# A change to a kernel

A Trainium2 kernel in raw Bass. Each change is traced through the code before it is run; then its result is given, and at the end why.

## The inputs

From the reference program:

~~~python
D_MODEL = 1024
BATCH = 1
SEQ = 256
DEPTH = 2
D_MIX = D_MODEL
HG_HEADS = 4
HG_DK = 64
HG_DV = 64
HG_QK = HG_HEADS * HG_DK
HG_W = HG_HEADS * HG_DV
GD_HEADS = 4
GD_DK = 128
GD_DV = 128
GD_QK = GD_HEADS * GD_DK
GD_W = GD_HEADS * GD_DV
RG_W = D_MIX - HG_W - GD_W
RG_BLOCKS = 4
RG_BD = RG_W // RG_BLOCKS
RG_C = 8.0
CONV_W = 4
D_FF = 2816
CHUNK = 64
EPS = 1e-6
SPLIT_SIZES = (HG_QK, HG_QK, HG_W, HG_W, GD_QK, GD_QK, GD_W, GD_W, GD_HEADS, GD_HEADS, RG_W, RG_W)
SPLIT_POINTS = tuple(int(p) for p in np.cumsum(SPLIT_SIZES)[:-1])
N_IN = int(sum(SPLIT_SIZES))
DEPTH_2 = 1
PLE_DIM = 256
RET_HEADS = 4
RET_QK_DIM = 256
RET_V_DIM = 512
RET_CHUNK = 128
RET_ROPE_BASE = 10000.0
DIL_GROUPS = ((128, 1), (512, 4), (2048, 16))
DIL_SLOTS = 8
DIL_HEAD_DIM = 64
DIL_BLOCK = 128
ROPE_THETA = 500000.0
ROPE_DIM = DIL_HEAD_DIM // 4
D_FF_2 = 4 * D_MODEL
RET_QK_W = RET_HEADS * RET_QK_DIM
RET_V_W = RET_HEADS * RET_V_DIM
DIL_HEADS = len(DIL_GROUPS) * DIL_SLOTS
def setup_inputs(seed=0):
    out = dict(first_inputs(seed))
    for name, value in second_inputs(seed + 1).items():
        if name != "x":
            out[name + "_2"] = value
    return out
def setup_inputs(seed=0):
    import zlib
    import numpy as np
    out = dict(_drawn_inputs(seed))
    spreads = {}
    factors = {'hg_norm_w': 4.696,
     'gd_norm_w': 3.373,
     'rg_br': 6.645,
     'rg_bi': 4.56,
     'norm_ffn2': 3.65,
     'b_gate_2': 8.0,
     'g_post_mix_2': 4.082,
     'g_pre_mlp_2': 12.963,
     'g_post_mlp_2': 19.656,
     'g_pre_ple_2': 33.549,
     'b_ple_gate_2': 64.0,
     'g_post_ple_2': 25.806}
    for name, (base, spread) in spreads.items():
        noise = np.random.default_rng([zlib.crc32(name.encode()), seed]).standard_normal(out[name].shape)
        drawn = base * np.exp(spread * noise) if base else spread * noise
        out[name] = jnp.asarray(drawn.astype(out[name].dtype))
    for name, factor in factors.items():
        out[name] = (out[name] * factor).astype(out[name].dtype)
    return out
~~~

## The kernel

This version passes the check below. Parts that the changes do not touch are left out, as marked.

~~~python
from contextlib import ExitStack
import numpy as np
import concourse.bass as bass
from concourse import mybir
ALU = mybir.AluOpType
ACT = mybir.ActivationFunctionType
AX = mybir.AxisListType
F32 = mybir.dt.float32
F32R = mybir.dt.float32r
I32 = mybir.dt.int32
P = 128
T = 256
NT = T // P
D = 1024
KD = D // P
# ... lines 16 to 23 left out
HP = P // 2
# ... lines 25 to 27 left out
DIL_G, DIL_S, DIL_D = 3, 8, 64
DIL_HALF = DIL_D // 4 // 2
RAW_SLOTS, SPLIT_SLOTS, OP_SLOTS = 3, 2, 4
AHEAD = ("gd_ss", "spread", "rg_scan", "hg_prep")
EARLY = 2
# ... lines 33 to 52 left out
def shape_constants():
# ... lines 54 to 82 left out
    parts = []
# ... lines 84 to 89 left out
def build(nc, ap, out, stop_at=None):
    ctx = ExitStack()
    with ctx:
        def sb(name, shape, dt=F32):
            return ctx.enter_context(nc.sbuf_tensor(name, shape, dt))
        sems = {}
        def sem(name):
            if name not in sems:
                sems[name] = ctx.enter_context(nc.semaphore(name))
            return sems[name]
# ... lines 100 to 104 left out
        op_hi = sb("op_hi", [P, OP_SLOTS, 2 * T], F32R)
# ... lines 106 to 108 left out
        sq = sb("sq", [P, KD, T])
        act_t = sb("act_t", [P, 2, 2 * T])
        hid = sb("hid", [P, 2, 2 * T])
        rstd = sb("rstd", [P, T])
# ... lines 113 to 121 left out
        colb = ctx.enter_context(nc.psum_tensor("colb", [P, 3, 2 * T], F32))
        aux = ctx.enter_context(nc.psum_tensor("aux", [P, 2 * T], F32))
# ... lines 124 to 127 left out
        def c(name, i=0, n=1, rows=P):
            o = COL_AT[name] + i
            return cols[0:rows, o:o + n]
# ... lines 131 to 133 left out
        ident, ones, head_ones = k("ident", 0, P), one_row[:, :], k("head_ones", 0, P)
# ... lines 135 to 183 left out
        def gained_chunk(t, n_ops, b):
            return t[:, (n_ops + b) % OP_SLOTS, :].rearrange("p (a t) -> p a t", t=T)
# ... lines 186 to 225 left out
        def panel(src, kt, ncols, kind, xop, ready, **more):
            nonlocal n_col, n_act, n_dve, n_row
            r = dict(p=len(panels), src=src, kt=kt, nc=ncols, kind=kind, xop=xop, ready=ready, **more)
            if kind != "row" and early[0]:
                n_scaled[0] += 1
                r.update(xop=g_op(early[1]["ops"]), ready=[], gained=count["fill"] if early[0] == EARLY else None, scaled=n_scaled[0],
                         norm=count["norm"], fill=early[1], half=EARLY - early[0])
# ... lines 233 to 248 left out
        def wide(w, c0, ready, dst):
            nonlocal n_col, n_act
            for half in range(2):
                get = (lambda kk, half=half: u_op(4 * half + kk))
                r = dict(p=len(panels), src=w[:, 4 * half:4 * half + 4, c0:c0 + 2 * PC], kt=KD // 2, nc=2 * PC, kind="W",
                         xop=get, ready=ready, half=half, c=n_col, by="act", dst=dst)
# ... lines 255 to 264 left out
        def g_op(n_ops):
            def get(kk):
                return tuple(gained_chunk(t, n_ops, kk // 2)[:, kk % 2, :] for t in (op_hi, op_lo))
# ... lines 268 to 270 left out
        def fill(**more):
# ... lines 272 to 275 left out
        def norm_sum(src, next_="x_update", **more):
            count["norm"] += 1
            step("norm_sum", n=count["norm"], src=src, x=count["x"], group=count["group"], next=next_, fill=count["fill"], **more)
            return count["norm"]
        def pre_norm(gain, at):
            step("gained", gain=gain, at=at, n=count["fill"] + 1)
            n = norm_sum("x", "fill", gain=gain, at=at)
            f = fill(norm=n, gain=gain, at=at)
            return f
        def x_update(kind, **more):
            count["x"] += 1
            step("x_update", kind=kind, group=count["group"], **more)
            if kind in ("half", "whole"):
                acc_reader[0] = ("x_updated", 4 * count["x"])
# ... lines 290 to 296 left out
        def op_tiles(r):
            def get(kk):
                s = r["r"] % OP_SLOTS
                return op_hi[:, s, T * kk:T * kk + T], op_lo[:, s, T * kk:T * kk + T]
            return get
        def kpn(w):
            return w.rearrange("(k p) n -> p k n", p=P)
        def row_gemm_panel(w, i, r, first, last, base=None):
            if r is not None:
                ready = [("op_ready", r["r"] + 1)]
                r["panel"] = len(panels)
                get = op_tiles(r)
            else:
                ready = base[0]
                get = (lambda kk, i=i: base[1](2 * i + kk))
            if first and acc_reader[0]:
                ready = ready + [acc_reader[0]]
            panel(kpn(w)[:, 2 * i:2 * i + 2, :], 2, D, "row", get, ready, first=first, last=last)
            if last:
                count["group"] += 1
        def ffn(layer, gain, gate, up, down):
            f = pre_norm(gain, KD * layer)
            n = D_FF // PC
            todo = None
            for i in range(n):
                g = panel(kpn(gate)[:, :, i * PC:(i + 1) * PC], KD, PC, "A", u_op, [("u_ready", 4 * f)],
                          by="act", evac=("silu_h", len(ops)))
                if (layer, i, gain) == (0, 1, "norm_ffn1"):
                    step("setup")
                if (layer, i, gain) == (0, 2, "norm_ffn1"):
# ... lines 327 to 329 left out
                u = panel(kpn(up)[:, :, i * PC:(i + 1) * PC], KD, PC, "A", u_op, [], by="dve",
# ... lines 331 to 334 left out
                step("op_hi", r=r)
# ... lines 336 to 338 left out
            x_update("half")
        def mixer(l):
            f = pre_norm("norm_mix", KD * l)
            w = kpn(ap["w_in"][l])
            ready = [("u_ready", 4 * f)]
            def cp(c0, n, kind, evac, by="act"):
                return panel(w[:, :, c0:c0 + n], KD, n, kind, u_op, ready, by=by, evac=evac)["n"]
            def y_operand(i, ready):
                r = operand(u32[:, 2 * i:2 * i + 2, :].rearrange("p a b -> p (a b)"), [ready])
                step("op_hi", r=r)
# ... lines 349 to 385 left out
            for i in range(1, 7):
                step("gd_y", l=l, i=i)
                for half in range(2):
                    if n < 9 and (half == 0 or i <= 3):
                        step("hg_level", l=l, n=n, evac=e)
                        n += 1
                    if half == 0:
                        step("gd_z", l=l, i=i)
                    if n <= 9 and (half == 0 or i <= 3) and n + 2 < 8:
# ... lines 395 to 420 left out
        def second_block():
            n = norm_sum("x")
            x_update("final", norm=n)
# ... lines 424 to 427 left out
            ready = [("u_ready", 4 * f)]
            def cp(c0, kind, evac):
                return panel(w[:, :, c0:c0 + PC], KD, PC, kind, u_op, ready, by="act", evac=evac)["n"]
# ... lines 431 to 447 left out
            for h in range(RET_H):
# ... lines 449 to 456 left out
                for i in range(2):
                    r = operand(ry[h % 2][:, 2 * i:2 * i + 2, :].rearrange("p a b -> p (a b)"), [("ret_y_ready", h + 1)])
                    step("op_hi", r=r)
# ... lines 460 to 481 left out
            for i in range(4):
                r = panel(w[:, :, 10752 + i * PC:10752 + (i + 1) * PC], KD, PC, "A", u_op, [], by="act",
# ... lines 484 to 488 left out
            for i in range(2):
                r = operand(u32[:, 2 * i:2 * i + 2, :].rearrange("p a b -> p (a b)"), [("dil_ot", i + 1)])
                step("op_hi", r=r)
# ... lines 492 to 499 left out
            for i in range(4):
                e = cp(11776 + i * PC, "A", ("gate_bias", sga[:, 2 * i:2 * i + 2, :], "b_gate_2", KD + 2 * i, None))
                step("mixed", i=i, evac=e, dil_op=rs_dil)
                r = operand(u32[:, 2 * i:2 * i + 2, :].rearrange("p a b -> p (a b)"), [("mixed_ready", i + 1)])
                step("op_hi", r=r)
# ... lines 505 to 508 left out
            n = norm_sum("acc")
            x_update("post", norm=n, gain="g_post_mix_2")
# ... lines 511 to 515 left out
            for i in range(16):
                panel(kpn(ap["w_up_2"][0])[:, :, i * PC:(i + 1) * PC], KD, PC, "A", u_op,
                      [("u_ready", 4 * f)], by="act", evac=("relu", len(ops)))
                step("relu2", r=len(ops), evac=n_act)
                if i == 1:
                    step("op_hi", r=todo)
# ... lines 522 to 524 left out
                r = operand(hid[:, len(ops) % 2, :], [("hid_ready", i + 1)] + [("panel_used", len(panels) + 1)] * (i == 0))
                todo = r
                if i:
                    step("op_hi", r=r)
# ... lines 529 to 531 left out
            step("op_hi", r=p_op)
            step("op_lo", r=p_op)
            n = norm_sum("acc")
            x_update("post", norm=n, gain="g_post_mlp_2")
# ... lines 536 to 539 left out
            for i in range(4):
                e = panel(kpn(ap["w_ple_gate_2"][0])[:, :, i * PC:(i + 1) * PC], KD, PC, "A", u_op,
                          [("u_ready", 4 * f)], by="act",
                          evac=("gate_bias", gate_t[:, 2 * i:2 * i + 2, :], "b_ple_gate_2", 2 * i, None))["n"]
            step("ple", evac=e)
            n = norm_sum("gated")
            x_update("post_gated", norm=n, gain="g_post_ple_2")
        if stop_at in (None, "first", "mix2", "mlp2"):
            second_block()
        for i, (what, r) in enumerate(schedule):
            if what == "x_update":
                r["gained"] = next((w for w, _ in schedule[i + 1:] if w in ("gained", "norm_sum")), None) == "gained"
        n_x, n_panels = count["x"], len(panels)
        def split_view(t, r):
            return t[:, r["p"] % SPLIT_SLOTS, 0:r["kt"] * r["nc"]]
# ... lines 555 to 557 left out
        def bank_done(eng, r, b):
            if b < 3:
                eng.wait_ge(sem("acc_bank"), 3 * (r["group"] - 1) + b + 1)
            else:
                eng.wait_ge(sem("panel_used"), r["panel"])
# ... lines 563 to 587 left out
        def _(sp):
            for b in range(4):
                sp.dma_start(x[:, 2 * b:2 * b + 2, :], ap["x_t"][:, 2 * b:2 * b + 2, :]).then_inc(sem(f"x_loaded{b}"), 16)
                if b == 0:
                    sp.dma_start(cols[:, :], ap["columns"]).then_inc(sem("cols_loaded"), 16)
            for what, r in schedule:
                if what == "panel":
# ... lines 595 to 601 left out
                    dst = raw[:, p % RAW_SLOTS, 0:r["kt"] * r["nc"]].rearrange("p (k n) -> p k n", k=r["kt"])
                    sp.dma_start(dst, r["src"]).then_inc(sem(f"raw_loaded{p % RAW_SLOTS}"), 16)
            sp.wait_ge(sem("x_updated"), 4 * n_x)
# ... lines 605 to 607 left out
        def _(pool):
# ... lines 609 to 630 left out
            def ret_tables(r):
                pool.wait_ge(sem("x_updated"), 4 * 7)
# ... lines 633 to 641 left out
            def rope(r):
# ... lines 643 to 645 left out
                a, b = sq[:, 0:4, :], sq[:, 4:8, :]
# ... lines 647 to 666 left out
            def load_p(r):
                pool.wait_ge(sem("x_updated"), 4 * 8)
# ... lines 669 to 675 left out
        def _(pe):
            def mm(o, a, b, start=True, stop=True):
                return pe.matmul(o, a, b, start=start, stop=stop, skip_group_check=True)
            def gemm(r):
                p = r["p"]
                for name, v in r["ready"]:
                    if name != "u_ready":
                        pe.wait_ge(sem(name), v)
                u_ready = dict(r["ready"]).get("u_ready")
                if r["kind"] not in ("row", "W") and r["c"] >= 3:
                    col_bank_free(pe, r["c"] - 3)
                pe.wait_ge(sem("w_hi_ready"), p + 1)
                pe.wait_ge(sem("w_lo_ready"), p + 1)
                wh = split_view(w_hi, r).rearrange("p (k n) -> p k n", k=r["kt"])
                wl = split_view(w_lo, r).rearrange("p (k n) -> p k n", k=r["kt"])
                if r["kind"] == "row":
                    order = [(kk, m) for kk in range(r["kt"]) for m in range(KD)]
                    if r["last"]:
                        order = [(kk, m) for b in range(4) for kk in range(r["kt"]) for m in (2 * b, 2 * b + 1)]
                    for kk, m in order:
                        xh, xl = r["xop"](kk)
                        o = acc[:, T * m:T * m + T]
                        m_ = slice(P * m, P * m + P)
                        mm(o, wh[:, kk, m_], xh, r["first"] and kk == 0 and m % 2 == 0, False)
                        mm(o, wh[:, kk, m_], xl, False, False)
                        last = mm(o, wl[:, kk, m_], xh, False, r["last"] and kk == r["kt"] - 1)
                        if r["last"] and kk == r["kt"] - 1 and m % 2 and m < KD - 1:
                            last.then_inc(sem("acc_bank"), 1)
                elif r["kind"] == "W":
                    for m in range(NT):
                        if r["half"] == 0:
                            col_bank_free(pe, r["c"] + m - 3)
                        o = colb[:, (r["c"] + m) % 3, :]
                        m_ = slice(P * m, P * m + P)
                        for kk in range(r["kt"]):
                            xh, xl = r["xop"](kk)
                            mm(o, xh[:, m_], wh[:, kk, :], r["half"] == 0 and kk == 0, False)
                            mm(o, xh[:, m_], wl[:, kk, :], False, False)
                            last = mm(o, xl[:, m_], wh[:, kk, :], False, r["half"] == 1 and kk == r["kt"] - 1)
# ... lines 715 to 750 stand in the diff
                for i in range(8):
                    last = mm(acc[:, T * i:T * i + T], ones, sq[:, i, :])
                last.then_inc(sem("gd_ss"), 1)
            def rg_gates(r):
                l = r["l"]
                pe.wait_ge(sem("gd_ss_read"), l + 1)
                pe.wait_ge(sem("rg_xc"), 2 * (l + 1))
                pe.wait_ge(sem("cst_loaded"), 16)
                pe.wait_ge(sem("rg_w_loaded"), 16)
                for g in range(2):
                    for t in range(2):
                        w = rg_w[:, (l * 4 + g * 2 + t) * P:(l * 4 + g * 2 + t + 1) * P]
                        last = mm(bank[g][:, T * t:T * t + T], w, xc[:, t, :])
                last.then_inc(sem("rg_gates"), 1)
            def spread(r):
                l = r["l"]
                pe.wait_ge(sem("gates_ready"), l + 1)
                pe.wait_ge(sem("rg_gates_read"), l + 1)
                for i in range(8):
                    mm(acc[:, T * i:T * i + T], k("sel", P * i, P, 8), gates_c[:, :])
                for j in range(NT):
                    last = pe.transpose(aux[:, 8 * j:8 * j + 8], gates_c[:, P * j:P * j + P], k("ident", 0, 8, 8))
                last.then_inc(sem("gates_spread"), 1)
            def gd_scores(r):
                l = r["l"]
                pe.wait_ge(sem("gates_read"), l + 1)
                pe.wait_ge(sem("gd_qk"), l + 1)
                for j in range(NT):
                    for h in range(GD_H):
                        kj = qkv[:, 4 + h, P * j:P * j + P]
                        mm(bank[j][:, P * h:P * h + P], kj, kj)
                        last = mm(bank[2 + j][:, P * h:P * h + P], kj, qkv[:, h, P * j:P * j + P])
                last.then_inc(sem("gd_scores"), 1)
            def gd_x0(r):
                l = r["l"]
                for j in range(NT):
                    pe.wait_ge(sem("gd_x"), 2 * l + j + 1)
                    for h in range(GD_H):
                        for b in halves:
                            at = slice(HP * h, HP * h + HP)
                            last = mm(bank[j][b, at], xx[b, j, 1, at], ident[b, b])
                    last.then_inc(sem("gd_x0"), 1)
            def gd_y(r):
                l, i = r["l"], r["i"]
                for j in range(NT):
                    pe.wait_ge(sem("gd_xx"), 12 * l + 2 * (i - 1) + j + 1)
                    for h in range(GD_H):
                        at = slice(HP * h, HP * h + HP)
                        if i < 6:
                            for b in halves:
                                last = mm(bank[2 + j][b, at], ltc[b, j, at], xx[b, j, 0, at])
                        else:
                            last = mm(bank[2 + j][halves[1], at], lto[halves[0], j, at], xx[halves[0], j, 0, at])
                    last.then_inc(sem("gd_y"), 1)
            def gd_z(r):
                l, i = r["l"], r["i"]
                for j in range(NT):
# ... lines 808 to 812 left out
                    for h in range(GD_H):
                        at, at2 = slice(HP * h, HP * h + HP), slice(HP * (4 + h), HP * (5 + h))
                        if i < 6:
                            for b in halves:
                                mm(bank[j][b, at], xx[b, j, 1, at], yl[b, j, at])
                            for b in halves:
                                last = mm(bank[j][b, at2], yl[b, j, at], xx[b, j, 1, at])
                        else:
                            last = mm(bank[2 + j][halves[0], at2], yl[halves[1], j, at],
                                      xt[halves[1], j, P * h + HP:P * h + P])
                    last.then_inc(sem("gd_z"), 1)
            def hg_level(r):
# ... lines 825 to 832 left out
                if n == 0:
                    for ch in range(2):
                        for par in range(2):
                            e = de[halves[par], 0, T * ch:T * ch + T]
                            last = mm(b[par][:, P * ch:P * ch + P], e[:, 0:P], e[:, P:T])
                for i in range(4 if n else 0):
                    ch, at, o = i // 2, P * (i % 2), slice(HP * i, HP * i + HP)
                    for s in range(1 if n == 1 else 2):
                        for par in range(2):
                            if n < 8:
                                e = de[halves[par], n % 4, T * ch + at + HP * s:T * ch + at + HP * s + HP]
                                a = q = e
                                if n == 1:
                                    q = de[halves[par], n % 4, T * ch + at + HP:T * ch + at + P]
                            else:
                                a, q = (v[halves[par], ch, at + HP * s:at + HP * s + HP] for v in (hk, hq))
                            last = mm(b[par][halves[s], o], a, q)
                last.then_inc(sem("hg_scores"), 1)
            def hg_out(r):
# ... lines 852 to 854 left out
                for par in range(2):
                    for ch in range(2):
                        h = 2 * ch + par
                        o = tail(l)[0][64 * par:64 * par + 64, T * ch:T * ch + T]
                        mm(o[:, 0:P], hv[:, 0, 64 * h:64 * h + 64], hat[:, par, 2 * ch, :])
                        mm(o[:, P:T], hv[:, 0, 64 * h:64 * h + 64], hax[:, par, P * ch:P * ch + P], True, False)
                        last = mm(o[:, P:T], hv[:, 1, 64 * h:64 * h + 64], hat[:, par, 2 * ch + 1, :], False, True)
                last.then_inc(sem("hg_o"), 1)
                for n in range(3):
# ... lines 864 to 867 left out
                    for h in range(GD_H):
                        src = qkv[:, 8 + h, P * n:P * n + P] if n < 2 else qkv[:, 4 + h, 0:P]
                        last = pe.transpose(aux[:, P * h:P * h + P], src, ident)
                    last.then_inc(sem("gd_turned"), 1)
            def gd_chunks(r):
                l = r["l"]
                hs = [slice(P * h, P * h + P) for h in range(GD_H)]
                def new_values(j, b):
                    pe.wait_ge(sem("gd_r"), 2 * l + j + 1)
                    for h in range(GD_H):
                        last = mm(tail(l)[b][:, hs[h]], xt[:, j, hs[h]], rr[:, h, :])
# ... lines 879 to 881 left out
                mm(tail(l)[1], head_ones, sq[:, 0:2, :].rearrange("p a b -> p (a b)")).then_inc(sem("hg_sum"), 1)
                pe.wait_ge(sem("gd_vs"), l + 1)
                for h in range(GD_H):
                    last = mm(tail(l)[0][:, hs[h]], ktok[:, h, :], vs[:, h, :])
                last.then_inc(sem("gd_state"), 1)
                pe.wait_ge(sem("gd_state_copied"), l + 1)
                for h in range(GD_H):
                    last = mm(tail(l)[1][:, hs[h]], qkv[:, 4 + h, P:T], st[:, h, :])
# ... lines 890 to 892 left out
                for h in range(GD_H):
                    o = tail(l)[(2, 0)[h // 2]][:, T * (h % 2):T * (h % 2) + T]
                    mm(o[:, 0:P], vn[:, 0, hs[h]], sc[:, 0, hs[h]])
                    mm(o[:, P:T], vn[:, 1, hs[h]], sc[:, 1, hs[h]], True, False)
                    last = mm(o[:, P:T], st[:, h, :], eq[:, h, :], False, True)
                    if h % 2:
                        last.then_inc(sem("gd_o"), 1)
            def gd_norm(r):
                for i in range(2):
                    pe.wait_ge(sem("gd_osq"), 2 * r["l"] + i + 1)
                    for h in range(2 * i, 2 * i + 2):
                        last = mm(tail(r["l"])[(1, 3)[i]][:, T * (h % 2):T * (h % 2) + T], ones, sq[:, 4 + h, :])
                    last.then_inc(sem("gd_osum"), 1)
            def ret_scores(r):
# ... lines 907 to 910 left out
                for s0, n, at in ((0, T, 0), (P, P, T)):
                    for i in range(2):
                        last = mm(aux[:, at:at + n], rqk[:, 8 + 2 * h + i, s0:s0 + P], rqk[:, 2 * h + i, s0:T], i == 0, i == 1)
                last.then_inc(sem("ret_scores"), 1)
            def ret_values(r):
# ... lines 916 to 920 left out
                for i in range(4):
                    o = colb[:, i // 2, T * (i % 2):T * (i % 2) + T]
                    e = slice(RET_V * h + P * i, RET_V * h + P * i + P)
                    mm(o, rv[:, 0, e], pr[:, 0:T], True, False)
                    last = mm(o[:, P:T], rv[:, 1, e], pr[:, T:T + P], False, True)
                last.then_inc(sem("ret_y"), 1)
            def ret_norm(r):
# ... lines 928 to 931 left out
                for i in range(4):
                    last = mm(colb[:, 2, 0:T], ones, sq[:, i, :], i == 0, i == 3)
                last.then_inc(sem("ret_sum"), 1)
            def dil_turn(r):
# ... lines 936 to 939 left out
                for j in range(NT):
                    d = dtok[:, i // 2 % 2, j, PC * (i % 2):PC * (i % 2) + PC]
                    for t in range(2):
                        last = pe.transpose(aux[:, T * t + P * j:T * t + P * j + P], d[:, P * t:P * t + P], ident)
                last.then_inc(sem("dil_turned"), 1)
            def dil(r):
# ... lines 946 to 948 left out
                def scores(i):
# ... lines 950 to 952 left out
                    for j, g, at, n, _ in dil_units[u]:
                        t = 4 * g + pair
                        for par in range(2):
                            last = mm(dil_banks[i % 2][par][:, at:at + n], qt[halves[par], t, P * j:P * j + P],
                                      kt_[halves[par], t, 0:n])
                    last.then_inc(sem("dil_scores"), 1)
                def turn(a):
# ... lines 960 to 962 left out
                    for g in range(DIL_G):
                        for b, at in enumerate((P * g, 3 * P + T * g, 3 * P + T * g + P)):
                            i = 3 * g + b
                            last = pe.transpose(colb[:, i // 4, P * (i % 4):P * (i % 4) + P], ds_[a % 4][:, at:at + P], ident)
                    last.then_inc(sem("dil_p_turned"), 1)
                def values(a):
# ... lines 969 to 971 left out
                    for j in range(NT):
                        at = 2 * DIL_D * (a % 4) + DIL_D * j
                        for g in range(DIL_G):
                            v = slice(64 * (8 * g + a), 64 * (8 * g + a) + 64)
                            for s in range(j + 1):
                                pt = dp[:, P * (3 * g + j + s):P * (3 * g + j + s + 1)]
                                for b in halves:
                                    last = mm(bank[3][b, at:at + DIL_D], pt[:, b], av[:, s, v],
# ... lines 980 to 1000 left out
            run = {"panel": gemm, "norm_sum": norm_sum, "gd_ss": gd_ss, "rg_gates": rg_gates,
# ... lines 1002 to 1009 left out
        def _(act):
# ... lines 1011 to 1015 left out
            def split_hi(r):
                p = r["p"]
                act.wait_ge(sem(f"raw_loaded{p % RAW_SLOTS}"), 16 * (p // RAW_SLOTS + 1))
                if p >= SPLIT_SLOTS:
                    act.wait_ge(sem("panel_used"), p - SPLIT_SLOTS + 1)
                act.activation(split_view(w_hi, r), raw[:, p % RAW_SLOTS, 0:r["kt"] * r["nc"]], ACT.Copy)\
                    .then_inc(sem("w_hi_ready"), 1)
            n_hi = [0]
            def split_hi_to(p):
                while n_hi[0] <= min(p, n_panels - 1):
                    split_hi(panels[n_hi[0]])
                    n_hi[0] += 1
# ... lines 1028 to 1032 left out
            def wide_out(r):
                if r["half"] == 0:
                    return
                n_wide[0] += 1
                if r.get("tok", 0) >= 2:
                    act.wait_ge(sem("dil_turned"), 2 * r["tok"] - 2)
                for m in range(NT):
                    if m == 0:
                        act.wait_ge(sem("wide_first"), n_wide[0])
                    else:
                        act.wait_ge(sem("panel_used"), r["p"] + 1)
                    act.activation(r["dst"][:, m, :], colb[:, (r["c"] + m) % 3, :], ACT.Copy).then_inc(sem("act_evac"), 1)
            def panel(r):
                split_hi_to(r["p"] + 1)
                if r.get("scaled"):
                    fill(r["fill"], r["half"])
                    split_hi_to(r["p"] + 2)
# ... lines 1050 to 1052 left out
                if r["kind"] == "row" or r["by"] != "act":
                    return
                if r.get("scaled"):
                    act.wait_ge(sem("scaled"), r["scaled"])
                else:
                    act.wait_ge(sem("panel_used"), r["p"] + 1)
                src = colb[:, r["c"] % 3, :]
                src2 = src.rearrange("p (a b) -> p a b", b=T)
                what = r["evac"]
                if what[0] == "silu_h":
                    act_t_free(what[1])
                    ins = act.activation(act_t[:, what[1] % 2, :], src, ACT.Silu)
                elif what[0] == "relu":
                    act_t_free(what[1])
                    ins = act.activation(act_t[:, what[1] % 2, :], src, ACT.Relu)
                elif what[0] == "tap":
                    act.activation(what[1], src2, ACT.Copy)
                    for t in range(2):
                        ins = act.activation(what[2][:, t, :], src2[:, t, :], ACT.Copy, scale=c("gd_conv_w", what[3] + t))
                elif what[0] == "gate_bias":
                    if what[4] is not None and what[4] >= 2:
                        act.wait_ge(sem("ya_gated"), what[4] - 1)
                    for m in range(2):
                        dst = what[1] if len(what[1].shape) == 3 else what[1].rearrange("p (a b) -> p a b", b=T)
                        ins = act.activation(dst[:, m, :], src2[:, m, :], ACT.Sigmoid, bias=c(what[2], what[3] + m))
                else:
                    fn = {"copy": ACT.Copy, "gelu": ACT.Gelu_apprx_tanh, "sigmoid": ACT.Sigmoid, "silu": ACT.Silu}[what[0]]
                    ins = act.activation(what[1], src2, fn)
                ins.then_inc(sem("act_evac"), 1)
            def ln_exp_tables():
                act.preload_act_table_set("natural_log_exp_and_others")
            def rstd_from(o, s, scale, b2=0.0):
# ... lines 1085 to 1098 stand in the diff
                        src = bank[b].rearrange("p (a t) -> p a t", t=T)
# ... lines 1100 to 1118 stand in the diff
                    act.activation(u_hi[:, 2 * i:2 * i + 2, :], u32[:, 2 * i:2 * i + 2, :], ACT.Copy)\
                        .then_inc(sem("u_hi_ready"), 1)
            def op_hi_(r):
                r = r["r"]
                for name, v in r["ready"]:
                    act.wait_ge(sem(name), v)
                if r["r"] >= OP_SLOTS:
                    act.wait_ge(sem("panel_used"), ops[r["r"] - OP_SLOTS]["panel"] + 1)
                src = r["src"]
                if isinstance(src, tuple):
                    src = u32[:, 2 * src[1]:2 * src[1] + 2, :].rearrange("p a b -> p (a b)")
                act.activation(op_hi[:, r["r"] % OP_SLOTS, :], src, ACT.Copy).then_inc(sem("op_hi_ready"), 1)
            def setup(r):
                act.wait_ge(sem("setup_a"), 1)
                act.activation(small[0:8, 34:36], c("a_log_rows", 0, 2, 8), ACT.Exp)
                act.activation(small[:, 36:40], small[:, 36:40], ACT.Exp, scale=-1.0)
                act.activation(small[:, 112:116], small[:, 112:116], ACT.Exp).then_inc(sem("setup_e"), 1)
            def gate_rows(r):
                l = r["l"]
                act.wait_ge(sem("gates_z"), l + 1)
                act.activation(gt[1], gt[0], ACT.Sigmoid).then_inc(sem("gates_sig"), 1)
                link(act.activation(gt[3], gt[2], ACT.Abs))
                act.activation(gt[4], gt[3], ACT.Exp, scale=-1.0).then_inc(sem("gates_e"), 1)
            def gd_conv(r):
                l, i = r["l"], r["i"]
                act.wait_ge(sem("gd_conv"), 2 * (6 * l + i + 1))
                s = slice(2 * i, 2 * i + 2)
                act.activation(qkv[:, s, :], qkv[:, s, :], ACT.Silu).then_inc(sem("gd_silu"), 1)
                if i < 4:
                    act.wait_ge(sem("gd_silu"), 6 * l + i + 1)
                    act.activation(sq[:, s, :], qkv[:, s, :], ACT.Square).then_inc(sem("gd_sq"), 1)
            def gd_ss(r):
                l = r["l"]
                ln_exp_tables()
                act.wait_ge(sem("gd_ss"), l + 1)
                flat = sq[:, :, :].rearrange("p a b -> p (a b)")
                act.activation(flat, acc[:, :], ACT.Ln, bias=bias_eps).then_inc(sem("gd_ss_read"), 1)
                act.wait_ge(sem("gd_ss_read"), l + 1)
                act.activation(flat[:, 0:1024], flat[:, 0:1024], ACT.Exp, scale=-0.5, bias=bias_lndk)
                act.activation(flat[:, 1024:2048], flat[:, 1024:2048], ACT.Exp, scale=-0.5).then_inc(sem("gd_rn"), 1)
            def rg_gates(r):
# ... lines 1160 to 1167 left out
                for t in range(2):
                    ins = act.activation(rt[:, t, :], r_ig[:, t, :], ACT.Tanh, scale=sp4[:, 2 * l + t:2 * l + t + 1])
                ins.then_inc(sem("rg_tanh"), 1)
            def rg_scan(r):
# ... lines 1172 to 1174 left out
                act.activation(rsq, rsq, ACT.Exp, scale=0.5).then_inc(sem("rg_root"), 1)
            def spread(r):
                l = r["l"]
                ln_exp_tables()
# ... lines 1179 to 1182 left out
            def hg_prep(r):
# ... lines 1184 to 1187 left out
                ln_exp_tables()
# ... lines 1189 to 1192 left out
            def gd_reset(l, j):
                yl4 = yl[:, j, :].rearrange("p (h t) -> p h t", t=HP)
                act.activation(yl4, bc(k("half_ident", 0, HP), 1, 4), ACT.Copy).then_inc(sem("gd_reset"), 1)
            def gd_x0(r):
                l = r["l"]
                for j in range(NT):
                    act.wait_ge(sem("gd_x0"), 2 * l + j + 1)
                    act.activation(xx[:, j, 0, :], bank[j][:, 0:4 * HP], ACT.Copy).then_inc(sem("gd_xx"), 1)
                for j in range(NT):
                    gd_reset(l, j)
            def gd_y(r):
                l, i = r["l"], r["i"]
                if i == 6:
                    b = halves[1]
                    for j in range(NT):
                        act.wait_ge(sem("gd_y"), 12 * l + 10 + j + 1)
                        act.activation(yl[b, j, :], bank[2 + j][b, 0:4 * HP], ACT.Copy).then_inc(sem("gd_y64"), 1)
            def gd_z(r):
                l, i = r["l"], r["i"]
                for j in range(NT):
# ... lines 1213 to 1216 left out
                    if i < 5:
                        act.activation(xx[:, j, :, :].rearrange("p a b -> p (a b)"), bank[j], ACT.Copy).then_inc(sem("gd_xx"), 1)
                        gd_reset(l, j)
                    elif i == 5:
                        act.activation(xx[lo, j, 0, :], bank[j][lo, 0:4 * HP], ACT.Copy).then_inc(sem("gd_xx"), 1)
                        act.activation(x4[hi, :, HP:P], z4[hi], ACT.Copy).then_inc(sem("gd_xt_diag"), 1)
                        act.activation(x4[lo, :, 0:HP], z4[lo], ACT.Copy)
                    else:
                        act.activation(x4[lo, :, HP:P], z4[lo], ACT.Copy).then_inc(sem("gd_solved"), 1)
            def hg_out(r):
# ... lines 1227 to 1229 left out
                act.activation(hat[lo].rearrange("p a b t -> p (a b) t")[:, :, 0:HP], hatc[lo].rearrange("p a b t -> p (a b) t"),
                               ACT.Copy).then_inc(sem("hg_turned"), 1)
                act.wait_ge(sem("hg_o"), l + 1)
                link(act.activation(ho, tail(l)[0].rearrange("p (a b) -> p a b", b=T), ACT.Copy))
                act.activation(sq[:, 0:2, :], ho, ACT.Square).then_inc(sem("hg_sq"), 1)
                for n in range(3):
                    act.wait_ge(sem("gd_turned"), 3 * l + n + 1)
                    dst = vtok[:, n, :] if n < 2 else ktok.rearrange("p a b -> p (a b)")
                    act.activation(dst, aux[:, :], ACT.Copy).then_inc(sem("gd_tok"), 1)
            def gd_chunks(r):
                l = r["l"]
                act.wait_ge(sem("hg_sum"), l + 1)
                rstd_from(hrs, tail(l)[1], 1.0 / HG_D).then_inc(sem("hg_rstd"), 1)
                act.wait_ge(sem("gd_state"), l + 1)
                act.activation(st.rearrange("p a b -> p (a b)"), tail(l)[0], ACT.Copy).then_inc(sem("gd_state_copied"), 1)
            def gd_norm(r):
                l = r["l"]
                for i in range(2):
                    s = slice(2 * i, 2 * i + 2)
                    act.wait_ge(sem("gd_o"), 2 * l + i + 1)
                    src = tail(l)[(2, 0)[i]].rearrange("p (a t) -> p a t", t=T)
                    act.activation(sq[:, 4 + 2 * i:6 + 2 * i, :], src, ACT.Square).then_inc(sem("gd_osq"), 1)
                for i in range(2):
                    act.wait_ge(sem("gd_osum"), 2 * l + i + 1)
                    rstd_from(grs[:, 2 * i:2 * i + 2, :].rearrange("p a b -> p (a b)"), tail(l)[(1, 3)[i]], 1.0 / GD_D)\
# ... lines 1255 to 1260 left out
            def ret_values(r):
                h = r["h"]
                if h == 0:
                    ln_exp_tables()
# ... lines 1265 to 1267 left out
                link(act.activation(ry[h % 2].rearrange("p a b -> p (a b)"), colb[:, 0:2, :].rearrange("p a b -> p (a b)"), ACT.Copy))
                act.activation(sq[:, 0:4, :], ry[h % 2], ACT.Square).then_inc(sem("ret_sq"), 1)
            def ret_norm(r):
# ... lines 1271 to 1274 left out
                rstd_from(rstd[:, :], colb[:, 2, 0:T], 1.0 / RET_V).then_inc(sem("ret_r_ready"), 1)
# ... lines 1276 to 1278 left out
            def dil_turn(r):
# ... lines 1280 to 1282 left out
                act.activation(dst, aux[:, :].rearrange("p (a b) -> p a b", b=T), ACT.Copy).then_inc(sem("dil_turn_copied"), 1)
            def dil(r):
                def weights(a):
                    act.wait_ge(sem("dil_max"), a + 1)
                    d = ds_[a % 4]
                    for j in range(NT):
                        at, n = (0, 3 * P) if j == 0 else (3 * P, 6 * P)
                        ins = act.activation(d[:, at:at + n], d[:, at:at + n], ACT.Exp,
# ... lines 1291 to 1293 left out
                def turned(a):
# ... lines 1295 to 1297 left out
                    act.activation(dp, colb[:, :, :].rearrange("p a b -> p (a b)")[:, 0:9 * P], ACT.Copy)\
# ... lines 1299 to 1304 left out
            run = {"panel": panel, "norm_sum": norm_sum, "op_hi": op_hi_, "setup": setup, "gate_rows": gate_rows,
# ... lines 1306 to 1309 left out
            for what, r in schedule:
                if what in AHEAD + ("gate_rows", "gd_conv", "rg_gates", "gd_chunks"):
                    split_hi_to(r["panel"] + 1)
# ... lines 1313 to 1315 left out
        def _(dve):
# ... lines 1317 to 1323 left out
            def split_lo(r):
                p = r["p"]
                dve.wait_ge(sem("w_hi_ready"), p + 1)
                tt(split_view(w_lo, r), raw[:, p % RAW_SLOTS, 0:r["kt"] * r["nc"]],
                   split_view(w_hi, r).bitcast(F32), ALU.subtract).then_inc(sem("w_lo_ready"), 1)
            n_lo = [0]
            def split_lo_to(p):
                while n_lo[0] <= min(p, n_panels - 1) and not panels[n_lo[0]].get("gained"):
                    split_lo(panels[n_lo[0]])
                    n_lo[0] += 1
            def panel(r):
                split_lo_to(r["p"] + 1)
                if r.get("scaled"):
                    fill(r["fill"], r["half"])
                if r["kind"] in ("row", "W"):
                    return
                src = colb[:, r["c"] % 3, :]
                if r.get("scaled"):
                    dve.wait_ge(sem("rstd_ready"), r["norm"])
                if r.get("scaled") or r["by"] == "dve":
                    dve.wait_ge(sem("panel_used"), r["p"] + 1)
                if r.get("scaled"):
                    s = src[:, 0:T * max(r["nc"] // P, 1)].rearrange("p (a t) -> p a t", t=T)
                    tt(s, s, bc(rstd[:, :], 1, r["nc"] // P), ALU.mult).then_inc(sem("scaled"), 1)
# ... lines 1348 to 1350 left out
                if r.get("scaled"):
# ... lines 1352 to 1369 left out
            def op_lo_(r):
# ... lines 1371 to 1376 left out
                tt(op_lo[:, s, :], src, op_hi[:, s, :].bitcast(F32), ALU.subtract).then_inc(sem("op_ready"), 1)
            def g_lo_(r, b):
                dve.wait_ge(sem("g_hi_ready"), 4 * (r["n"] - 1) + b + 1)
                hi, lo = gained_chunk(op_hi, r["op"], b), gained_chunk(op_lo, r["op"], b)
                for t in range(2):
                    ins = stt(lo[:, t, :], x[:, 2 * b + t, :], c(r["gain"], r["at"] + 2 * b + t), hi[:, t, :].bitcast(F32),
                              ALU.mult, ALU.subtract)
                ins.then_inc(sem("gained"), 1)
            def gained(r):
                for b in range(4):
                    if r["nx"] == 0:
                        dve.wait_ge(sem(f"x_loaded{b}"), 16)
# ... lines 1389 to 1396 left out
            def fill(r, half):
                dve.wait_ge(sem("rstd_ready"), r["norm"])
                dve.wait_ge(sem("panel_used"), r["panel"])
                for i in range(2 * half, 2 * half + 3):
                    if i < 2 * half + 2:
                        s = slice(2 * i, 2 * i + 2)
                        for kk in (2 * i, 2 * i + 1):
                            ins = stt(u32[:, kk, :], x[:, kk, :], c(r["gain"], r["at"] + kk), rstd[:, :], ALU.mult, ALU.mult)
                        ins.then_inc(sem("u32_ready"), 1)
                    if i > 2 * half:
                        dve.wait_ge(sem("u_hi_ready"), 4 * (r["n"] - 1) + i)
                        s = slice(2 * i - 2, 2 * i)
                        tt(u_lo[:, s, :], u32[:, s, :], u_hi[:, s, :].bitcast(F32), ALU.subtract).then_inc(sem("u_ready"), 1)
            update = [None]
            def x_update(r):
                def chunk(b):
                    s = slice(2 * b, 2 * b + 2)
                    if r["kind"] in ("half", "whole"):
                        bank_done(dve, r, b)
                        ins = stt(x[:, s, :], bank[b].rearrange("p (a t) -> p a t", t=T),
                                  0.5 if r["kind"] == "half" else 1.0, x[:, s, :], ALU.mult, ALU.add)
                    elif r["kind"] == "final":
                        for i in (2 * b, 2 * b + 1):
                            ins = stt(x[:, i, :], x[:, i, :], c("norm_final", i), rstd[:, :], ALU.mult, ALU.mult)
                    else:
                        ins = tt(x[:, s, :], x[:, s, :], u32[:, s, :], ALU.add)
                    ins.then_inc(sem("x_updated"), 1)
                    dve.wait_ge(sem("x_updated"), 4 * (r["nx"] - 1) + b + 1)
                if r["kind"] not in ("half", "whole"):
                    dve.wait_ge(sem("rstd_ready"), r["norm"])
                if r["kind"] in ("post", "post_gated"):
                    for i in range(KD):
                        src = acc[:, T * i:T * i + T] if r["kind"] == "post" else gate_t[:, i, :]
                        ins = stt(u32[:, i, :], src, c(r["gain"], i), rstd[:, :], ALU.mult, ALU.mult)
# ... lines 1431 to 1436 left out
                update[0] = chunk
                if not r["gained"]:
                    for b in range(4):
                        chunk(b)
# ... lines 1441 to 1476 left out
            def gate_cum(r):
# ... lines 1478 to 1483 left out
                for j in range(NT):
                    s = slice(P * j, P * j + P)
# ... lines 1486 to 1489 left out
            def spread(r):
                l = r["l"]
                dve.wait_ge(sem("gates_spread"), l + 1)
                link(dve.tensor_copy(gcol, aux[:, 0:16]))
# ... lines 1494 to 1522 left out
            def gd_ss(r):
                l = r["l"]
                dve.wait_ge(sem("gd_rn"), l + 1)
                tt(qkv[:, 0:8, :], qkv[:, 0:8, :], sq[:, :, :], ALU.mult).then_inc(sem("gd_qk"), 1)
# ... lines 1527 to 1668 left out
            def ret_scores(r):
# ... lines 1670 to 1673 left out
                tt(rp[:, h % 2, :], aux[:, 0:3 * P], dec[:, h, :], ALU.mult).then_inc(sem("ret_p_ready"), 1)
# ... lines 1675 to 1681 left out
            def ya_(r):
                dve.wait_ge(sem("panel_used"), r["panel"])
# ... lines 1684 to 1703 left out
            def dil(r):
# ... lines 1705 to 1715 left out
                for p in range(DIL_S // 2):
                    for u in range(3):
                        i = 3 * p + u
                        dve.wait_ge(sem("dil_scores"), i + 1)
                        for par in range(2):
                            if p >= 2 and u == 0:
                                dve.wait_ge(sem("dil_p_turned"), 2 * (p - 2) + par + 1)
                            n, at = sum(v[3] for v in dil_units[u]), dil_units[u][0][4]
# ... lines 1724 to 1745 left out
            def yb_(r):
                dve.wait_ge(sem("panel_used"), r["panel"])
# ... lines 1748 to 1761 left out
            def ple(r):
                dve.wait_ge(sem("act_evac"), r["evac"])
                dve.wait_ge(sem("panel_used"), r["panel"])
# ... lines 1765 to 1778 left out
            dve.wait_ge(sem("cols_loaded"), 16)
# ... lines 1780 to 1823 left out
~~~

## The check

Each version is built for the chip and then run in the instruction-level simulator with its race detector on. The run must end, and the outputs must be finite and agree with the reference within bounds. A version can fail by a data race, a semaphore race, a deadlock, NaN or inf, wrong values, a read of memory that it has not written, or a refusal by the build. The simulator fills memory that was never written with NaN and refuses most reads of bytes that still belong to an earlier tile. The race detector takes semaphore waits and drains, with what follows from them, as order. Queue order serves between TensorE's matmuls and transposes, except in the row-tile case below; on another engine it does not order a compute instruction's write after an earlier compute instruction's read, whatever the distance. It also counts as data races, when nothing orders them, two engines on one PSUM bank and 32-partition quadrant, reads included; two matmuls from different row tiles of one tiling mode into one bank and quadrant; and two Pool instructions in which different Q7 cores both read or both write the same 16 partitions, the cores being counted from each operand's start partition. A wait on an engine's compute instruction covers its earlier compute instructions. Most reads of SBUF or PSUM bytes last written under another tensor's name are refused, padding included.

## Change 1, to the kernel above

~~~diff
--- before.py
+++ after.py
@@ -715,36 +715,47 @@
                         if r["half"] == 1 and m == 0:
                             last.then_inc(sem("wide_first"), 1)
                 else:
-                    for m in range(max(r["nc"] // P, 1)):
-                        o = colb[:, r["c"] % 3, T * m:T * m + T]
-                        for kk in range(r["kt"]):
-                            xh, xl = r["xop"](kk)
-                            if m == 0 and kk % 2 == 0 and r.get("gained"):
-                                pe.wait_ge(sem("gained"), 4 * (r["gained"] - 1) + kk // 2 + 1)
-                            if m == 0 and kk % 2 == 0 and u_ready:
-                                pe.wait_ge(sem("u_ready"), u_ready - 3 + kk // 2)
+                    for kk in range(r["kt"]):
+                        xh, xl = r["xop"](kk)
+                        if kk % 2 == 0 and r.get("gained"):
+                            pe.wait_ge(sem("gained"), 4 * (r["gained"] - 1) + kk // 2 + 1)
+                        if kk % 2 == 0 and u_ready:
+                            pe.wait_ge(sem("u_ready"), u_ready - 3 + kk // 2)
+                        if kk == 4 and r.get("half") == 1:
+                            parts_sum(r)
+                        for m in range(max(r["nc"] // P, 1)):
+                            o = colb[:, r["c"] % 3, T * m:T * m + T]
                             m_ = slice(P * m, P * m + P)
                             if r["kind"] == "A":
                                 trio = ((wh[:, kk, m_], xh), (wh[:, kk, m_], xl), (wl[:, kk, m_], xh))
                             else:
                                 trio = ((xh[:, m_], wh[:, kk, :]), (xl[:, m_], wh[:, kk, :]), (xh[:, m_], wl[:, kk, :]))
                             for i, (a, b) in enumerate(trio):
-                                last = mm(o, a, b, kk == 0 and i == 0, kk == r["kt"] - 1 and i == 2)
-                            if m == 0 and kk % 2 and r.get("gained"):
-                                sums(r["norm"], kk // 2)
+                                last = mm(o, a, b, kk == 0 and m == 0 and i == 0, kk == r["kt"] - 1 and i == 2)
+                    if r.get("gained"):
+                        last.then_inc(sem("panel_used"), 1)
+                        parts(r["norm"])
+                        return
                 last.then_inc(sem("panel_used"), 1)
-            def sums(n, b):
+            def parts(n):
                 if n == 1:
                     pe.wait_ge(sem("ones_set"), 1)
-                pe.wait_ge(sem("sq_ready"), 4 * (n - 1) + b + 1)
-                for kk in (2 * b, 2 * b + 1):
+                pe.wait_ge(sem("sq_ready"), 4 * n)
+                for kk in range(KD):
+                    g = slice(32 * (kk % 4), 32 * (kk % 4) + 32)
+                    last = mm(aux[g, 0:T], ones[:, 0:32], sq[:, kk, :], kk < 4, kk >= 4)
+                last.then_inc(sem("norm_parts"), 1)
+            def parts_sum(r):
+                pe.wait_ge(sem("parts_copied"), r["fill"]["n"])
+                mm(aux[:, T:2 * T], ones, rstd[:, :]).then_inc(sem("norm_summed"), 1)
+            def norm_sum(r):
+                if r["next"] == "fill":
+                    return
+                for kk in range(KD):
+                    if kk % 2 == 0:
+                        pe.wait_ge(sem("sq_ready"), 4 * (r["n"] - 1) + kk // 2 + 1)
                     last = mm(aux[:, 0:T], ones, sq[:, kk, :], kk == 0, kk == KD - 1)
-                if b == 3:
-                    last.then_inc(sem("norm_summed"), 1)
-            def norm_sum(r):
-                if r["next"] != "fill":
-                    for b in range(4):
-                        sums(r["n"], b)
+                last.then_inc(sem("norm_summed"), 1)
             def gd_ss(r):
                 l = r["l"]
                 pe.wait_ge(sem("gd_sq"), 4 * l + 4)
@@ -1085,14 +1096,24 @@
                 link(act.activation(o, s, ACT.Ln, bias=bias_eps, scale=scale))
                 return act.activation(o, o, ACT.Exp, scale=-0.5, bias=b2)
             def norm_sum(r):
-                for b in range(4):
+                def chunk(b):
+                    if r["x"] == 0:
+                        act.wait_ge(sem(f"x_loaded{b}"), 16)
+                        act.wait_ge(sem("cols_loaded"), 16)
+                    else:
+                        act.wait_ge(sem("x_updated"), 4 * (r["x"] - 1) + b + 1)
+                def high(b):
+                    chunk(b)
+                    if b == 3:
+                        act.wait_ge(sem("panel_used"), r["panel"])
+                    for t in range(2):
+                        ins = act.activation(gained_chunk(op_hi, r["op"], b)[:, t, :], x[:, 2 * b + t, :], ACT.Copy,
+                                             scale=c(r["gain"], r["at"] + 2 * b + t))
+                    ins.then_inc(sem("g_hi_ready"), 1)
+                def square(b):
                     s = slice(2 * b, 2 * b + 2)
                     if r["src"] == "x":
-                        if r["x"] == 0:
-                            act.wait_ge(sem(f"x_loaded{b}"), 16)
-                            act.wait_ge(sem("cols_loaded"), 16)
-                        if r["x"]:
-                            act.wait_ge(sem("x_updated"), 4 * (r["x"] - 1) + b + 1)
+                        chunk(b)
                         src = x[:, s, :]
                     elif r["src"] == "acc":
                         bank_done(act, r, b)
@@ -1100,19 +1121,29 @@
                     else:
                         act.wait_ge(sem("gated_ready"), b + 1)
                         src = gate_t[:, s, :]
-                    if r["src"] == "x" and r["next"] == "fill":
-                        if b == 3:
-                            act.wait_ge(sem("panel_used"), r["panel"])
-                        for t in range(2):
-                            ins = act.activation(gained_chunk(op_hi, r["op"], b)[:, t, :], x[:, 2 * b + t, :], ACT.Copy,
-                                                 scale=c(r["gain"], r["at"] + 2 * b + t))
-                        ins.then_inc(sem("g_hi_ready"), 1)
                     act.activation(sq[:, s, :], src, ACT.Square).then_inc(sem("sq_ready"), 1)
-                if r["next"] == "fill":
-                    split_hi_to(r["panel"] + (r["n"] > 1))
+                if r["next"] != "fill":
+                    for b in range(4):
+                        square(b)
+                    ln_exp_tables()
+                    act.wait_ge(sem("norm_summed"), r["n"])
+                    rstd_from(rstd[:, :], aux[:, 0:T], 1.0 / D).then_inc(sem("rstd_ready"), 1)
+                    return
+                for b in range(2):
+                    high(b)
+                    square(b)
+                if r["n"] > 1:
+                    split_hi_to(r["panel"] + 1)
+                for b in (2, 3):
+                    high(b)
+                for b in (2, 3):
+                    square(b)
+                split_hi_to(r["panel"] + 1)
+                act.wait_ge(sem("norm_parts"), r["fill"] + 1)
+                act.activation(rstd[:, :], aux[:, 0:T], ACT.Copy).then_inc(sem("parts_copied"), 1)
                 ln_exp_tables()
                 act.wait_ge(sem("norm_summed"), r["n"])
-                rstd_from(rstd[:, :], aux[:, 0:T], 1.0 / D).then_inc(sem("rstd_ready"), 1)
+                rstd_from(rstd[:, :], aux[:, T:2 * T], 1.0 / (32 * D)).then_inc(sem("rstd_ready"), 1)
             def fill(r, half):
                 for i in (2 * half, 2 * half + 1):
                     act.wait_ge(sem("u32_ready"), 4 * (r["n"] - 1) + i + 1)
~~~

### Trace

1. The hunks in order.
 - PE `gemm`, last branch: the loops become kk outer, m inner. The start flag becomes `kk == 0 and m == 0 and i == 0`, on `colb` bank `c % 3`.
 - PE `gemm`, same branch: a `half == 1` panel calls `parts_sum` at kk = 4, and a gained panel calls `parts` after its `panel_used` increment.
 - PE sums: `sums` is replaced by `parts` (aux quadrants, columns 0:T, semaphore `norm_parts`) and `parts_sum` (aux columns T:2T, waits `parts_copied`, increments `norm_summed`). `norm_sum` keeps the full sum for the other norms.
 - ACT `norm_sum`: split into `chunk`, `high` and `square`, with weight splits moved. A Copy of aux into `rstd` is added, and for fills `rstd_from` reads aux T:2T with scale `1.0 / (32 * D)`.

2. Does m = 1 start cleanly without its own start flag? At kk = 0, m = 0, i = 0 the matmul writes columns 0:256 of bank `c % 3` with start set. The Trainium skill's PSUM page says this clears the written bits of the whole 2 KiB bank on each quadrant written. With nc = 256 both m trips write 128 partitions, so m = 1 at kk = 0, i = 0 finds clear bits in columns 256:512 and overwrites. Its i = 1 and 2 then add. At kk = 4 and kk = 7 there is no start, so both halves accumulate. For m = 0 alone nothing differs. The old form cleared the bank again at m = 1, after m = 0 was complete, and nothing depended on that clear.

3. The waits inside the kk loop: `gained` value `4 * (r["gained"] - 1) + kk // 2 + 1` gives +1, +2, +3, +4 at kk = 0, 2, 4, 6, ahead of every use of that chunk for both m. `u_ready - 3 + kk // 2` does the same and ends at `u_ready`. Both cover the moved reads.

4. The sum itself. For kk = 0..3, `g` is partitions 0:32, 32:64, 64:96, 96:128 with start; for kk = 4..7 the same quadrants without start. Each start clears only its own quadrant of aux, so quadrant 1's start does not touch quadrant 0's bits. Every row of quadrant q then holds the sum over all partitions of `sq[:, q]` plus `sq[:, q + 4]`. `ones.T @ rstd` over 128 partitions counts each quadrant 32 times, giving 32 times the total; `1.0 / (32 * D)` undoes that. The value is right if `ones` is all ones, which the old sum also required.

5. Are the operands legal? `ones[:, 0:32]` with K = 128 and output partitions starting at 96: the Trainium skill lists 0/32/64/96 as start partitions for a column tile. Output is [32, 256], inside one bank. All eight matmuls use every row, so no two row tiles meet in aux. `rstd` is float32 [128, 256], the dtype of `sq`, and is moving operand for `ones` as `sq` was. Whether the builder derives column tile 96 unaided is not printed; `bank[2 + j][b, at]` shows that outputs starting at 64 are accepted.

6. Can aux collide between engines? PE writes parts, then increments `norm_parts`; ACT waits `norm_parts` at `r["fill"] + 1`, copies 0:T, and increments `parts_copied`. PE waits `parts_copied` at `r["fill"]["n"]` before writing T:2T. ACT waits `norm_summed` before reading. No two accesses overlap. The clear in `parts_sum` removes bits only, and columns 0:T have already been read. Earlier ACT reads of aux precede `sq_ready`, and earlier DVE reads precede the `x_updated` that ACT waits on before squaring.

7. Counters: `gained` carries n = `count["fill"] + 1`, and its panel's value, read after the fill, equals that n. So the first fill gives `norm_parts` 1 and `parts_copied` 1. Norm n gives exactly one `norm_summed`, from `parts_sum` or from PE `norm_sum`. PE reaches them in schedule order, and ACT waits for each before starting the next norm. One producer engine per semaphore.

8. Is `rstd` overwritten while still read? The Copy now writes it before the final sum. Its previous DVE readers (`x_update`, scaled panels, fill) come before `x_updated` chunk 3, which ACT's `chunk(3)` waits on. In the "final" update, chunk 3 itself reads `rstd`, and its increment is on the last of those instructions. The Ln then overwrites `rstd` after PE has read it, by `norm_summed`, which also orders Copy before Ln. In between, DVE cannot read partial sums: it waits `rstd_ready` at the norm's number.

9. Does the new dependence on the second panel close a cycle? `rstd_ready` now needs PE at kk = 4 of panel p + 1, hence both its weight splits.
 - High half: ACT calls `split_hi_to(r["panel"] + 1)` before waiting on `norm_parts`. With `r["panel"]` = p (the count of panels issued, as its use with `panel_used` shows), that covers p and p + 1. The slot wait for p + 1 is `panel_used >= p`, already demanded by `high(3)`. For n = 1, p + 1 = 1 has no slot wait.
 - Low half: DVE `panel` runs `split_lo_to(r["p"] + 1)` before `fill`, where `rstd_ready` is awaited. The gained panel's own low split is in unprinted lines of `gained`; panel p + 1 has `gained=None`, so the loop does not stop there.
 - Column bank: `col_bank_free(pe, c - 3)` concerns a column panel older than p, evacuated before this norm on ACT.
 - `parts` blocks PE on `sq_ready` 4n; squares 2 and 3 wait only on x chunks already waited on by `high`. No cycle shows. Steps between the two scaled panels in the left-out mixer lines cannot be checked; in `ffn` and the MLP none is a PE step.

10. The early split for n > 1 sits between chunks 1 and 2 and waits for `panel_used` = p. The last row panel needs operands prepared earlier in the schedule, not `g_hi` 2 or 3, so it finishes. If DVE is at `g_lo_` for chunk 2, it waits for ACT, and ACT waits for PE only; PE's old panel already has its low split. That closes without a loop.

11. `op_hi` slots: `high(0..2)` overwrite slots of operands used before the last row panel; after an `ffn` or the mixer, `x_updated` follows an `acc_bank` increment in that panel, and TensorE matmuls complete in order. `high(3)` waits `panel_used`. `sq`: its next writers on ACT come after `norm_parts` or `norm_summed`, so after PE's reads. The Pool `rope` writes to `sq` have unprinted waits.

12. Weighing: arithmetic, clear regions, counters and the two-stage handshake hold on the printed lines. The riskiest new access is the Copy of partial sums into `rstd`, closed by `chunk(3)`'s `x_updated` wait before it and by `norm_summed` after it. Residual doubt rests on the builder at output partition 96 and on unprinted schedule lines. The forecast is that the version will pass.

Verdict before the run: it passes the check (chance of passing: 85 in 100).

### Result

The version passed the check. It also gave the right result on a Trainium2 chip.

## Why change 1 passed

A near version deadlocked:

~~~text
DeadlockException: Deadlock detected!
simulate(): machine quiescent with 23 timeline(s) still parked — deadlock:
  core 0 I-1166: parked on SemWait { wait: SyncWait { sync_type: semaphore, id: 110, ant_name: Some("w_hi_ready"), wait_mode: sem_ge_imm, wait_value: Some(2), wait_reg: None }, receive_overhead_ns: 12 }
  core 0 I-16447: parked on SemWait { wait: SyncWait { sync_type: semaphore, id: 137, ant_name: Some("norm_summed"), wait_mode: sem_ge_imm, wait_value: Some(1), wait_reg: None }, receive_overhead_ns: 8 }
[cut]
~~~

From that version to this one:

~~~diff
--- before.py
+++ after.py
@@ -1139,5 +1139,5 @@
                 for b in (2, 3):
                     square(b)
-                split_hi_to(r["panel"])
+                split_hi_to(r["panel"] + 1)
                 act.wait_ge(sem("norm_parts"), r["fill"] + 1)
                 act.activation(rstd[:, :], aux[:, 0:T], ACT.Copy).then_inc(sem("parts_copied"), 1)
~~~

The riskiest place is a cycle through the second panel. `rstd_ready` now needs `parts_sum`, which PE issues inside the `half == 1` panel at `kk == 4`. That panel starts only after `pe.wait_ge(sem("w_hi_ready"), p + 1)`, so ACT must have split its weights before it blocks on `norm_summed`. The line after the last squares, `split_hi_to(r["panel"] + 1)`, does this.

For norms with `r["n"] > 1` the earlier conditional split already reaches that panel. Only the first norm depends on the later line. `split_hi` for panel 1 has no `panel_used` wait, since `p >= SPLIT_SLOTS` is false.

The near version had `split_hi_to(r["panel"])` there. At the first norm that splits panel 0 alone, and ACT then waits for `norm_summed` 1 (I-16447, likely ACT). The other printed wait, `w_hi_ready` at 2 (I-1166), is panel 1's: likely PE's `gemm` or DVE's `split_lo`, as the message names no engine. ACT would split panel 1 only after that wait, so the circle closes.

The deciding rule is in the code and the message: an engine must issue what its awaited signal needs before it waits. Simulator and chip both passed this version; the near version on a chip is not run.

The trace in hindsight. Step 9 decided it: it found that `rstd_ready` needs "both its weight splits" of the second panel and closed this with `split_hi_to(r["panel"] + 1)`, including the first norm. The near version confirms that dependence.

Step 10 has a false clause: "ACT waits for PE only". `split_hi` also waits on `raw_loaded`, which SP's DMA increments; the conclusion survives.

Steps 9 and 11 leaned on left-out lines: the gained panel's low split, `col_bank_free`, mixer and MLP steps between the scaled panels, and the waits around `rope`. Step 8 also assumed no unseen reader of `rstd`. The pass settles these for the simulated schedule, and the build's acceptance of an output at partition 96.

To carry over. When a statistic that an engine waits for is moved inside a later panel, check that this engine issues its own share of that panel's inputs before the wait, and run the first trip separately where an earlier issue is conditional, as with `r["n"] > 1`.
